# A change to a kernel

A Trainium2 kernel in Tile. Each change is traced through the code before it is run; then its result is given, and at the end why.

## The inputs

From the reference program:

~~~python
D_MODEL = 1024
BATCH = 1
SEQ = 2048
DEPTH = 2
MEM_LEN = 256
MIX_W = D_MODEL
GROUP_W = MIX_W // 4
N_FOX_HEADS = 4
N_SB_HEADS = 4
N_MLA_HEADS = 4
N_MEM_HEADS = 4
HEAD_DIM = GROUP_W // 4
MLA_Q_RANK = 256
MLA_KV_RANK = 128
MLA_NOPE = HEAD_DIM
MLA_ROPE = 32
MLA_V = GROUP_W // N_MLA_HEADS
ROPE_THETA = 10000.0
BLOCK_Q = 128
LN_EPS = 1e-5
RMS_EPS = 1e-6
FOX_FORGET_BIAS_INIT = 3.0
DEEPNORM_ALPHA = (2 * DEPTH) ** 0.25
DEEPNORM_BETA = (8 * DEPTH) ** -0.25
SPLIT_SIZES = (GROUP_W, GROUP_W, GROUP_W, N_FOX_HEADS,
               GROUP_W, GROUP_W, GROUP_W,
               MLA_Q_RANK, MLA_KV_RANK, MLA_ROPE,
               GROUP_W,
               MIX_W)
IN_COLS = sum(SPLIT_SIZES)
kernel_name = 'hybrid_fox_stickbreak_mla_memory_deepnorm'
_drawn_inputs = setup_inputs
def setup_inputs(seed: int = 0) -> dict:
    key = jax.random.key(seed)
    ks = jax.random.split(key, 18)
    f32 = jnp.float32
    nrm = lambda k, shape: jax.random.normal(k, shape, f32)
    return {
        'x': nrm(ks[0], (BATCH, SEQ, D_MODEL)),
        'mem': nrm(ks[1], (BATCH, MEM_LEN, D_MODEL)),
        'ln_in_g': 1.0 + 0.02 * nrm(ks[2], (D_MODEL,)),
        'ln_in_b': 0.02 * nrm(ks[3], (D_MODEL,)),
        'mem_ln_g': 1.0 + 0.02 * nrm(ks[4], (D_MODEL,)),
        'mem_ln_b': 0.02 * nrm(ks[5], (D_MODEL,)),
        'w_in': nrm(ks[6], (DEPTH, D_MODEL, IN_COLS)) * D_MODEL ** -0.5,
        'b_forget': FOX_FORGET_BIAS_INIT + 0.1 * nrm(ks[7], (DEPTH, N_FOX_HEADS)),
        'mla_q_norm_g': 1.0 + 0.02 * nrm(ks[8], (DEPTH, MLA_Q_RANK)),
        'w_mla_q_up': nrm(ks[9], (DEPTH, MLA_Q_RANK, N_MLA_HEADS * (MLA_NOPE + MLA_ROPE))) * MLA_Q_RANK ** -0.5,
        'mla_kv_norm_g': 1.0 + 0.02 * nrm(ks[10], (DEPTH, MLA_KV_RANK)),
        'w_mla_kv_up': nrm(ks[11], (DEPTH, MLA_KV_RANK, N_MLA_HEADS * (MLA_NOPE + MLA_V))) * MLA_KV_RANK ** -0.5,
        'w_mem_kv': nrm(ks[12], (DEPTH, D_MODEL, 2 * GROUP_W)) * D_MODEL ** -0.5,
        'w_out': nrm(ks[13], (DEPTH, MIX_W, D_MODEL)) * (MIX_W ** -0.5 * DEEPNORM_BETA),
        'ln_g': 1.0 + 0.02 * nrm(ks[14], (DEPTH, D_MODEL)),
        'ln_b': 0.02 * nrm(ks[15], (DEPTH, D_MODEL)),
    }
def setup_inputs(seed=0):
    import zlib
    import numpy as np
    out = dict(_drawn_inputs(seed))
    spreads = {}
    factors = {'mem': 3.798,
     'ln_in_g': 2.77,
     'ln_in_b': 2.906,
     'mem_ln_g': 8.0,
     'mem_ln_b': 8.0,
     'b_forget': 64.0,
     'mla_q_norm_g': 8.0,
     'w_mla_q_up': 3.846,
     'mla_kv_norm_g': 8.0,
     'w_mla_kv_up': 3.198,
     'w_mem_kv': 3.494}
    for name, (base, spread) in spreads.items():
        noise = np.random.default_rng([zlib.crc32(name.encode()), seed]).standard_normal(out[name].shape)
        drawn = base * np.exp(spread * noise) if base else spread * noise
        out[name] = __import__('jax').numpy.asarray(drawn.astype(out[name].dtype))
    for name, factor in factors.items():
        out[name] = (out[name] * factor).astype(out[name].dtype)
    return out
~~~

## The kernel

This version passes the check below. Parts that the changes do not touch are left out, as marked.

~~~python
import math
from contextlib import ExitStack
import concourse.bass as bass
import concourse.tile as tile
from concourse import mybir
from concourse.masks import make_identity
from concourse._compat import with_exitstack
F16 = mybir.dt.float16
BF16 = mybir.dt.bfloat16
F32 = mybir.dt.float32
I32 = mybir.dt.int32
AF = mybir.ActivationFunctionType
ALU = mybir.AluOpType
AX = mybir.AxisListType
D = 1024
S = 2048
DEPTH = 2
MEM = 256
P = 128
KC = D // P
NT = S // P
NCH = S // 512
LN_EPS = 1e-5
RMS_EPS = 1e-6
ALPHA = (2 * DEPTH) ** 0.25
HEAD_SCALE = 0.125
MLA_SCALE = 96.0 ** -0.5
EXPM = 0x7F800000
NEG = -1.0e38
C_Q = {"fox": 0, "sb": 772, "mem": 1956}
C_K = {"fox": 256, "sb": 1028}
C_V = {"fox": 512, "sb": 1284}
C_F, C_CQ, C_KR, C_G = 768, 1540, 1924, 2212
E20 = 2.0 ** -20
LEAST = 2.0 ** -103
NSC = 240
TOP = 2.0 ** 15
LN_TOP = 15.0 * math.log(2.0)
MEM_AT = 1
SCORE_AHEAD = {"fox": 60}
PLAN = [['lat'], ['fox0'], ['fox1'], ['mla0'], ['mla1'], ['mem0', 'sb0'], ['mem1', 'sb1']]
TURNS = {'mem': [1, 1, 1, 0, 0, 1, 0, 0]}
KCOF = {"fox": 0, "sb": 2, "mla": 4, "mem": 6}
@with_exitstack
def hybrid_kernel(ctx: ExitStack, tc: tile.TileContext, x, mem, ln_in_g, ln_in_b, mem_ln_g, mem_ln_b,
                  w_in, b_forget, mla_q_norm_g, w_mla_q_up, mla_kv_norm_g, w_mla_kv_up, w_mem_kv,
                  w_out, ln_g, ln_b, cos_t, sin_t, cs_d, out):
    nc = tc.nc
    x = x[0]
    mem = mem[0]
    out = out[0]
    def pool(name, bufs, space=None):
        if space is None:
            return ctx.enter_context(tc.tile_pool(name=name, bufs=bufs))
        return ctx.enter_context(tc.tile_pool(name=name, bufs=bufs, space=space))
    cp = pool("cp", 1)
    hp = pool("hp", NCH)
    kp = pool("kp", 5)
    vp = pool("vp", 5)
    qp = pool("qp", 2)
    stp = pool("stp", 2)
    rawp = pool("rawp", 5)
    wp = pool("wp", 6)
    ptp = pool("ptp", 2)
    sbp = pool("sbp", 8)
    phl = pool("phl", 3)
    gp = pool("gp", 3)
    op = pool("op", 1)
    smp = pool("smp", 12)
    sm2 = pool("sm2", 2)
    scp = pool("scp", 1)
    ps_s = pool("ps_s", 4, bass.MemoryType.PSUM)
    ps_o = pool("ps_o", 2, bass.MemoryType.PSUM)
    ps_p = pool("ps_p", 2, bass.MemoryType.PSUM)
    dr = pool("dr", 1, bass.MemoryType.DRAM)
    V, A, G, T = nc.vector, nc.scalar, nc.gpsimd, nc.tensor
    dma = nc.sync.dma_start
    dmaT = nc.sync.dma_start_transpose
    uid = [0]
    def nm(s):
        uid[0] += 1
        return f"{s}_{uid[0]}"
    id_bf = cp.tile([P, P], BF16, name="id_bf")
    make_identity(nc, id_bf)
    ones_bf = cp.tile([8, P], BF16, name="ones_bf")
    G.memset(ones_bf, 1.0)
    id_f = cp.tile([P, P], F32, name="id_f")
    make_identity(nc, id_f)
    masks = {}
    for kind, base in (("c", 0), ("s", -1)):
        m = cp.tile([P, P], BF16, name="mask_" + kind)
# ... lines 92 to 94 left out
    sc_all = scp.tile([P, NSC], F32, name="sc_all")
    sc_at = [0]
    def sc_tile(n=1):
        sc_at[0] += n
        assert sc_at[0] <= NSC
        return sc_all[:, sc_at[0] - n:sc_at[0]]
    def pow2(bound, n=1):
        s, u = sc_tile(n), sc_tile(n)
        V.tensor_scalar(s.bitcast(I32), bound.bitcast(I32), EXPM, EXPM, op0=ALU.bitwise_and, op1=ALU.bitwise_xor)
        V.tensor_scalar(u.bitcast(I32), bound.bitcast(I32), EXPM, None, op0=ALU.bitwise_and)
        V.tensor_scalar(u, u, 0.5, None, op0=ALU.mult)
        return s, u
    def to_bound(m):
        V.tensor_scalar(m, m, 2.0 ** -13, LEAST, op0=ALU.mult, op1=ALU.max)
    def absmax(dst, src):
        V.tensor_reduce(dst, src, axis=AX.X, op=ALU.max, apply_absolute_value=True)
    def allmax(m, n):
        e = smp.tile([P, 8], F32, name=nm("am"), tag="am", bufs=4)
        V.tensor_scalar(e[:, :n].bitcast(I32), m[:, :n].bitcast(I32), EXPM, None, op0=ALU.bitwise_and)
        ps = ps_p.tile([P, 512], F32, name=nm("pm"), tag="p")
        T.matmul(ps[0:n, 0:P], e.bitcast(BF16)[:, 1:2 * n:2], id_bf, start=True, stop=True)
        t = smp.tile([8, 2], F32, name=nm("at"), tag="at", bufs=4)
        V.tensor_reduce(t[0:n, 0:1], ps[0:n, 0:P], axis=AX.X, op=ALU.max)
        d = smp.tile([8, 8], BF16, name=nm("ad"), tag="ad", bufs=4)
        V.tensor_scalar(d[0:n, 0:n], id_bf[0:n, 0:n], t[0:n, 0:1], None, op0=ALU.mult)
        T.matmul(ps[:, P:P + n], ones_bf[0:n, :], d[0:n, 0:n], start=True, stop=True)
        return ps[:, P:P + n]
    def split(hi, lo, src, s, eng=0):
        A.activation(hi, src, AF.Copy, scale=s)
        V.scalar_tensor_tensor(lo, src, s, hi, op0=ALU.mult, op1=ALU.subtract)
    def raw_tile():
        return rawp.tile([P, 512], F32, name=nm("raw"), tag="raw")
    def wprep(groups, extra=None):
        m = smp.tile([P, 8], F32, name=nm("wm"), tag="wm", bufs=4)
        t = smp.tile([P, 2], F32, name=nm("wt"), tag="wt", bufs=4)
        raws, at = [], 0
        for g, (srcs, _) in enumerate(groups):
            own = []
            for j, src in enumerate(srcs):
                for a in range(2):
                    r = raw_tile()
                    dma(r.rearrange("p (k n) -> p k n", n=P), src[a * 512:(a + 1) * 512].rearrange("(k p) n -> p k n", p=P))
                    absmax(m[:, at:at + 1], r)
                    at += 1
                    own.append(r)
            n = 2 * len(srcs)
            V.tensor_reduce(t[:, g:g + 1], m[:, at - n:at], axis=AX.X, op=ALU.max)
            raws.append(own)
        n = len(groups)
        if extra:
            extra(t[:, n:n + 1])
            n += 1
        to_bound(t[:, :n])
        ss, us = pow2(allmax(t, n), n)
        out = []
        for g, (srcs, dst) in enumerate(groups):
            res, s = [], ss[:, g:g + 1]
            for j in range(len(srcs)):
                if dst is None:
                    w = wp.tile([P, 2, KC, P], F16, name=nm("w"), tag="w")
                    res.append(w)
                for a in range(2):
                    rv = raws[g][2 * j + a].rearrange("p (k n) -> p k n", n=P)
                    if dst is None:
                        split(w[:, 0, a * 4:a * 4 + 4], w[:, 1, a * 4:a * 4 + 4], rv, s)
                    else:
                        his, los = dst(j, 0, a), dst(j, 1, a)
                        c = 4 // len(his)
                        for i in range(len(his)):
                            split(his[i], los[i], rv[:, i * c:(i + 1) * c], s)
            out.append((res, s, us[:, g:g + 1]))
        if extra:
            out.append((ss[:, n - 1:n], us[:, n - 1:n]))
        return out
    def bound_gb(g, b, f):
        m = smp.tile([P, 8], F32, name=nm("gb"), tag="gb", bufs=4)
        absmax(m[:, 0:1], g)
        if b is None:
            V.tensor_scalar(m[:, 2:3], m[:, 0:1], f * 2.0 ** -13, LEAST, op0=ALU.mult, op1=ALU.max)
        else:
            absmax(m[:, 1:2], b)
            V.tensor_scalar(m[:, 2:3], m[:, 0:1], m[:, 1:2], f, op0=ALU.add, op1=ALU.mult)
            to_bound(m[:, 2:3])
        return pow2(m[:, 2:3])
    def rsqrt(v, n, pool=False):
        y = smp.tile([P, 8], F32, name=nm("ry"), tag="ry", bufs=4)[:, :n]
        t = smp.tile([P, 8], F32, name=nm("rt"), tag="rt", bufs=4)[:, :n]
        A.activation(y, v, AF.Sqrt)
        V.reciprocal(y, y)
        if pool:
            G.tensor_tensor(t, y, v, op=ALU.mult)
            G.tensor_tensor(t, t, y, op=ALU.mult)
            G.tensor_scalar(t, t, -0.5, 1.5, op0=ALU.mult, op1=ALU.add)
            G.tensor_tensor(v, t, y, op=ALU.mult)
            return
        V.tensor_tensor(t, y, v, op=ALU.mult)
        V.scalar_tensor_tensor(t, t, -0.5, y, op0=ALU.mult, op1=ALU.mult)
        V.scalar_tensor_tensor(v, t, 1.5, y, op0=ALU.add, op1=ALU.mult)
    def granule(name, shape=(P, 1024), dt=F32):
        return sbp.tile(list(shape), dt, name=nm(name), tag="sb")
    def load_gb(g, b, scaled=True):
        t = [granule("gb"), granule("gb")]
        for a, row in zip(t, (g, b)):
            dma(a, row.partition_broadcast(P))
        if not scaled:
            return t, None, None
        s, u = bound_gb(t[0], t[1], 32.0)
        for a in t:
            V.tensor_scalar(a, a, s, None, op0=ALU.mult)
        return t, s, u
    def layer_norm(xs, gb, spread=(), pool=False):
        n = len(xs)
        mv = smp.tile([P, 2, 4], F32, name=nm("mv"), tag="mv", bufs=4)
        for t, xt in enumerate(xs):
            st = sm2.tile([P, 2, 6], F32, name=nm("bst"), tag="bst")
            xv = xt.rearrange("p (a f) -> p a f", a=2)
            for a in range(2):
                V.bn_stats(st[:, a], xv[:, a])
            V.bn_aggr(mv[:, :, t], st)
        V.tensor_scalar(mv[:, 1, :n], mv[:, 1, :n], LN_EPS, None, op0=ALU.add)
        rsqrt(mv[:, 1, :n], n, pool)
        for t, xt in enumerate(xs):
            V.scalar_tensor_tensor(xt, xt, mv[:, 0, t:t + 1], gb[0], op0=ALU.subtract, op1=ALU.mult)
            if t in spread:
                A.activation(xt, xt, AF.Copy, scale=mv[:, 1, t:t + 1])
                G.tensor_tensor(xt, xt, gb[1], op=ALU.add)
            else:
                V.scalar_tensor_tensor(xt, xt, mv[:, 1, t:t + 1], gb[1], op0=ALU.mult, op1=ALU.add)
    def to_T(xt, dst, pool_lo):
        hi, lo, both = hl_tile(D)
        A.copy(hi, xt)
        (G if pool_lo else V).tensor_tensor(lo, xt, hi, op=ALU.subtract)
        dmaT(dst, both)
    def mm3(ps, lw, rw, first=True, last=True):
        n = len(lw)
        for k in range(n):
            (lh, ll), (rh, rl) = lw[k], rw[k]
            T.matmul(ps, lh, rh, start=(first and k == 0), stop=False)
            T.matmul(ps, lh, rl, start=False, stop=False)
            T.matmul(ps, ll, rh, start=False, stop=(last and k == n - 1))
    def stack(ps, s, dst, n=512):
        for h in range(2):
            src = ps[h * 64:(h + 1) * 64, :n]
            sh = s if isinstance(s, float) else s[h * 64:(h + 1) * 64]
            A.activation(dst[0:64, h, :n], src, AF.Copy, scale=sh)
            V.scalar_tensor_tensor(dst[64:128, h, :n], src, sh, dst[0:64, h, :n], op0=ALU.mult, op1=ALU.subtract)
    def q_stack(ps, s, dst):
        stack(ps, s, dst[:, :, 0])
        dma(dst[0:64, :, 1], dst[64:128, :, 0])
        dma(dst[64:128, :, 1], dst[0:64, :, 0])
    def wops(w):
        return [(w[:, 0, k], w[:, 1, k]) for k in range(KC)]
    memTd = dr.tile([P, 2, KC, MEM], F16, name="memTd")
    def mem_prologue():
        at = sc_at[0]
        gb, s, u = load_gb(mem_ln_g, mem_ln_b)
        sc_at[0] = at
        V.tensor_copy(mem_su[0], s)
        V.tensor_copy(mem_su[1], u)
        mt2 = ptp.tile([P, 2, KC, MEM], F16, name=nm("memT"), tag="pt")
        for t in range(2):
            xt = granule("mx")
            dma(xt, mem[t * P:(t + 1) * P])
            layer_norm([xt], gb)
            to_T(xt, mt2[:, :, :, t * P:(t + 1) * P], True)
        dma(memTd, mt2)
    def s_tile():
        return ps_s.tile([P, 512], F32, name=nm("s"), tag="s")
    def scores(kind, h, i, b, qs, ks, qr, kr):
# ... lines 264 to 266 left out
        parts = []
        with tc.high_priority(offset=SCORE_AHEAD.get(kind, 0)):
            for o in range(0, n, 512):
                c, m = 2 * b + o // 512, min(512, n - o)
                ps = s_tile()
                diag = c == i // 4
                for v in range(npass):
# ... lines 274 to 276 left out
                    else:
                        T.matmul(ps[:, :m], qr[:, h, j * P:(j + 1) * P], kr[:, c * 4:c * 4 + m // P, :], start=False, stop=last)
                if diag:
                    T.matmul(ps[:, m - P:m], id_bf, masks["s" if kind == "sb" else "c"], start=False, stop=True)
                parts.append((ps, o, m))
        return parts, n
    def pcol(pt, a, k, kb, j0):
        c1 = 16 + a * kb[1] + k
        if j0:
            return pt[:, c1, :]
        c0 = a * kb[0] + k
        return pt[:, c0:c1 + 1:c1 - c0, :]
    def hl_tile(n):
        t = phl.tile([P, 2048], F16, name=nm("hl"), tag="phl")
        return t[:, :n], t[:, n:2 * n], t[:, :2 * n]
    def emit_T(both, n, pt, j):
        dmaT(pt[:, 16 * j:16 * j + 2 * (n // P), :], both)
    def softmax_tiles(kind, h, g, qs, ks, qr, kr, fb, sc, nsc, su):
        sm = smp.tile([P, 2, 8], F32, name=nm("sm"), tag="sm", bufs=8)
        nb = g // 4 + 1
        at, n_ = [[], []], [0, 0]
        for j in range(2):
            for b in range(nb):
                parts, n = scores(kind, h, 2 * g + j, b, qs, ks, qr, kr)
                t = granule("sb")[:, :n]
                for ps, o, m in parts:
                    mx = sm[:, j, 4 + n_[j]:5 + n_[j]]
                    n_[j] += 1
                    if kind == "fox":
                        V.tensor_tensor_reduce(t[:, o:o + m], ps[:, :m], fb[b][:, o:o + m], 1.0, -3.0e38, ALU.add, ALU.max, mx)
                    else:
                        V.tensor_scalar(t[:, o:o + m], ps[:, :m], 1.0, None, op0=ALU.mult, op1=ALU.max, accum_out=mx)
                at[j].append(t)
        top = sm[:, :, 4:5]
        if n_[0] > 1:
            top = sm[:, :, 0:1]
            V.tensor_reduce(top, sm[:, :, 4:4 + n_[0]], axis=AX.X, op=ALU.max)
        V.tensor_scalar(sm[:, :, 2:3], top, nsc, LN_TOP, op0=ALU.mult, op1=ALU.add)
        col = h * 4 + 2 * (g % 2)
        for j in range(2):
            for b, t in enumerate(at[j]):
                A.activation(t, t, AF.Exp, scale=sc, bias=sm[:, j, 2:3], accum_out=su[:, b, col + j:col + j + 1])
        def half(b, pt):
            for j in range(2):
                t = at[j][b]
                n = min(1024, (2 * g + j + 1) * P - 1024 * b)
                hi, lo, both = hl_tile(n)
                A.copy(hi, t)
                G.tensor_tensor(lo, t, hi, op=ALU.subtract)
                emit_T(both, n, pt, j)
        return half
    def stick_tile(h, i, j, qs, ks, sc, nsc):
        carry = [None]
        def half(b, pt):
            parts, n = scores("sb", h, i, b, qs, ks, None, None)
            keep, w = granule("kp")[:, :n], granule("sg")[:, :n]
            for ps, o, m in parts:
                A.activation(keep[:, o:o + m], ps[:, :m], AF.Sigmoid, scale=nsc)
                A.activation(w[:, o:o + m], ps[:, :m], AF.Sigmoid, scale=sc)
            cy = TOP if carry[0] is None else carry[0]
            V.tensor_tensor_scan(keep[:, ::-1], keep[:, ::-1], keep[:, ::-1], cy, op0=ALU.mult, op1=ALU.bypass)
            G.tensor_scalar(w[:, n - 1:n], w[:, n - 1:n], cy, 1.0, op0=ALU.mult, op1=ALU.mult)
            G.tensor_tensor(w[:, :n - 1], w[:, :n - 1], keep[:, 1:n], op=ALU.mult)
            if b:
                ct = smp.tile([P, 8], F32, name=nm("cy"), tag="cy", bufs=8)
                V.tensor_copy(ct[:, 0:1], keep[:, 0:1])
                carry[0] = ct[:, 0:1]
            hi, lo, both = hl_tile(n)
            A.copy(hi, w)
            V.tensor_tensor(lo, w, hi, op=ALU.subtract)
            emit_T(both, n, pt, j)
        return half
    def gate_sig(w, u, c, hops_c):
        ps = ps_s.tile([P, 512], F32, name=nm("pg"), tag="s")
        mm3(ps, wops(w), hops_c)
        sg = gp.tile([P, 512], F32, name=nm("sg"), tag="sg")
        A.activation(sg, ps, AF.Sigmoid, scale=u)
        V.scalar_tensor_tensor(sg, ps, 2.0 ** -50, sg, op0=ALU.mult, op1=ALU.mult)
        return sg
    def gate_tanh(w, u2, c, hops_c):
        ps = ps_s.tile([P, 512], F32, name=nm("pg"), tag="s")
        mm3(ps, wops(w), hops_c)
        sg = gp.tile([P, 512], F32, name=nm("sg"), tag="sg")
        A.activation(sg, ps, AF.Tanh, scale=u2)
        V.scalar_tensor_tensor(sg, sg, 1.0, ps, op0=ALU.add, op1=ALU.mult)
        return sg
    def norm_gate(sg, su, nb):
        if nb == 2:
            V.tensor_tensor(su[:, 0], su[:, 0], su[:, 1], op=ALU.add)
        V.reciprocal(su[:, 0], su[:, 0])
        rx = stp.tile([P, 4, 2, 64], F32, name=nm("rx"), tag="hilo")
        A.activation(rx, su[:, 0].rearrange("p (h t o) -> p t h o", h=2, o=1).broadcast_to([P, 4, 2, 64]),
                     AF.Copy, scale=2.0 ** -36)
        rb = ps_o.tile([P, 512], F32, name=nm("rb"), tag="o")
        for t in range(4):
            T.transpose(rb[:, t * P:(t + 1) * P], rx[:, t].rearrange("p h d -> p (h d)"), id_f)
        V.tensor_tensor(sg, sg, rb, op=ALU.mult)
    def half_sum(o, og, h):
        own, other = (o[h * 64:(h + 1) * 64], o[64 - h * 64:128 - h * 64])
        dst = og[h * 64:(h + 1) * 64]
        A.copy(dst, other)
        V.tensor_tensor(dst, own, dst, op=ALU.add)
    def emit_g(og, sg, dst):
        G.tensor_tensor(og, og, sg, op=ALU.mult)
        for u in range(2):
            src = og[:, u * 256:(u + 1) * 256]
            gh = op.tile([P, 2, 256], F16, name=nm("gh"), tag="gh")
            A.copy(gh[:, 0], src)
            G.tensor_tensor(gh[:, 1], src, gh[:, 0], op=ALU.subtract)
            dma(dst[:, :, u * 256:(u + 1) * 256], gh)
    def layer(l, hT, s_h, u_h, ah):
        gd = dr.tile([KC, P, 2, S], F16, name=f"gd{l}")
        fds = dr.tile([2, 2, S], F32, name=f"fds{l}")
        ctd = dr.tile([NCH, P, 3, 2, 512], F16, name=f"ctd{l}")
        krd = dr.tile([P, NT, P], F16, name=f"krd{l}")
        fd = dr.tile([4, S], F32, name=f"fd{l}")
        fld = dr.tile([4, S], F32, name=f"fld{l}")
        U_G = sc_tile(8)
        W = w_in[l]
        info = {}
        def hops(c, kcs=range(KC)):
            return [(hT[c][:, 0, k, :], hT[c][:, 1, k, :]) for k in kcs]
        def htile(c, t):
            return [(hT[c][:, 0, k, t * P:(t + 1) * P], hT[c][:, 1, k, t * P:(t + 1) * P]) for k in range(KC)]
        def S_of(s, u, s_x, u_x):
            S_, U_ = sc_tile(), sc_tile()
            V.tensor_scalar(S_, s, s_x, E20, op0=ALU.mult, op1=ALU.mult)
            V.tensor_scalar(U_, u, u_x, 2.0 ** 20, op0=ALU.mult, op1=ALU.mult)
            return S_, U_
        def latent():
# ... lines 407 to 414 left out
            for k in range(0, KC, 2):
                for a in range(2):
                    if k < 4:
                        if k % 4 == 0:
                            w4 = wp.tile([P, 4, 512], F16, name=nm("w"), tag="w")
                            for i in range(0, 4, 2):
                                wl[k + i, a] = w4[:, i:i + 2, :420]
                    else:
                        w2 = (kp, vp)[a].tile([P, 2, 512], F16, name=nm("w"), tag="kv"[a])
                        wl[k, a] = w2[:, :, :420]
            def lat_w(o):
                return lambda j, a, b: [wl[k, a][:, :, o + j * P:o + (j + 1) * P] for k in range(4 * b, 4 * b + 4, 2)]
# ... lines 427 to 440 left out
            V.tensor_scalar(u_f, u4, u_h, None, op0=ALU.mult)
            info["lat"] = (s_cq, u_cq, s_ck, u_ck, S_kr, U_kr)
            yield
            for c in range(NCH):
                raws = [granule("craw", (P, 2, 384)) for _ in range(2)]
                raw = [raws[t // 2][:, t % 2] for t in range(4)]
                kf = op.tile([P, 4, 36], F32, name=nm("kf"), tag="kf", bufs=2)
                ss = smp.tile([P, 8], F32, name=nm("ss"), tag="ss", bufs=4)
                for t in range(4):
                    ps = ps_s.tile([P, 512], F32, name=nm("pl"), tag="s")
                    for o, e in (((0, 256), (256, 420)) if l == 0 and c == 0 else ((0, 420),)):
                        mm3(ps[:, o:e], htile(c, t), [(a[:, o:e], b2[:, o:e]) for a, b2 in lops])
                    A.copy(raw[t], ps[:, :384])
                    A.copy(kf[:, t], ps[:, 384:420])
                    junk = stp.tile([P, 256], F32, name=nm("junk"), tag="hilo")
                    A.activation(junk, ps[:, 0:256], AF.Square, scale=uu[:, 0:1], accum_out=ss[:, 2 * t:2 * t + 1])
# ... lines 457 to 464 left out
                cT = ptp.tile([P, 3, 2, 512], F16, name=nm("cT"), tag="pt")
                for t in range(4):
# ... lines 467 to 470 left out
                    hl = phl.tile([P, 3, 2, P], F16, name=nm("chl"), tag="phl")
# ... lines 472 to 477 left out
                kt = phl.tile([P, 4, P], F16, name=nm("krt"), tag="phl")
                x1, x2 = kf[:, :, 0:16], kf[:, :, 16:32]
                cst = op.tile([P, 2, 4, 16], F32, name=nm("cst"), tag="gh")
                dma(cst[:, 0], cos_t[:, 4 * c:4 * c + 4])
                dma(cst[:, 1], sin_t[:, 4 * c:4 * c + 4])
                cb, sb_ = cst[:, 0], cst[:, 1]
                rt = stp.tile([P, 4, 4, 16], F32, name=nm("rrt"), tag="hilo")
                V.tensor_tensor(rt[:, :, 0], x1, cb, op=ALU.mult)
                V.tensor_tensor(rt[:, :, 1], x2, sb_, op=ALU.mult)
                V.tensor_tensor(rt[:, :, 2], x1, sb_, op=ALU.mult)
                V.tensor_tensor(rt[:, :, 3], x2, cb, op=ALU.mult)
                V.tensor_tensor(rt[:, :, 0], rt[:, :, 0], rt[:, :, 1], op=ALU.subtract)
                V.tensor_tensor(rt[:, :, 1], rt[:, :, 2], rt[:, :, 3], op=ALU.add)
                rr = rt[:, :, 0:2].rearrange("p t a d -> p t (a d)")
                A.activation(kt[:, :, 0:32], rr, AF.Copy, scale=E20)
                V.scalar_tensor_tensor(kt[:, :, 64:96], rr, E20, kt[:, :, 0:32], op0=ALU.mult, op1=ALU.subtract)
                V.tensor_copy(kt[:, :, 32:64], kt[:, :, 0:32])
                V.tensor_copy(kt[:, :, 96:128], kt[:, :, 64:96])
                krT = phl.tile([P, 4, P], F16, name=nm("krT"), tag="phl")
                dmaT(krT, kt.rearrange("p t d -> p (t d)"))
                dma(krd[:, 4 * c:4 * c + 4], krT)
                pf = ps_s.tile([P, 512], F32, name=nm("pf"), tag="s")
                for t in range(4):
                    T.transpose(pf[0:4, t * P:(t + 1) * P], kf[:, t, 32:36], id_f)
                fl = stp.tile([4, 512], F32, name=nm("fl"), tag="hilo")
                A.activation(fl, pf[0:4], AF.Copy, scale=u_f[0:4])
                dma(fld[:, c * 512:(c + 1) * 512], fl)
                yield
        def mla_up(p):
# ... lines 507 to 512 left out
            m = smp.tile([P, 8], F32, name=nm("wm"), tag="wm", bufs=4)
# ... lines 514 to 517 left out
            w = wp.tile([P, 2048], F16, name=nm("w"), tag="w")
# ... lines 519 to 540 left out
        def mla_chunk(c, wq, wk, a_n, a_r, qs):
            cT = []
            for b in range(3):
                t = raw_tile().bitcast(F16).rearrange("p (a s) -> p a s", a=2)
                dma(t, ctd[c, :, b])
                cT.append((t[:, 0], t[:, 1]))
            ps = ps_p.tile([P, 512], F32, name=nm("pk"), tag="p")
            mm3(ps, [(wk[:, 0, 0], wk[:, 1, 0])], cT[2:])
            kst = kp.tile([P, 2, 512], F16, name=nm("k"), tag="k")
            stack(ps, E20, kst)
            ps = ps_p.tile([P, 512], F32, name=nm("pq"), tag="p")
# ... lines 552 to 555 left out
            ps = ps_p.tile([P, 512], F32, name=nm("pr"), tag="p")
            mm3(ps, [(wq[:, 0, k, 128:256], wq[:, 1, k, 128:256]) for k in range(2)], cT[:2])
            V.tensor_tensor(cs, ps, cs, op=ALU.mult)
            rr = stp.tile([64, 512], F32, name=nm("rr"), tag="hilo")
            V.tensor_tensor(rr, cs[0:64], cs[64:128], op=ALU.add)
            qr = wp.tile([P, 2, 512], F16, name=nm("qr"), tag="w")
# ... lines 562 to 567 left out
            ps = ps_p.tile([P, 512], F32, name=nm("pv"), tag="p")
# ... lines 569 to 572 left out
        def v_evac(ps):
            vt = vp.tile([P, 4, 2, P], F16, name=nm("v"), tag="v")
            src = ps.rearrange("p (a d) -> p a d", d=64)
            dv = vt.rearrange("p t h d -> p (t h) d")
            A.activation(dv[:, :, 0:64], src, AF.Copy, scale=E20)
            V.scalar_tensor_tensor(dv[:, :, 64:128], src, E20, dv[:, :, 0:64], op0=ALU.mult, op1=ALU.subtract)
            return vt
        def forget():
            f_all = ptp.tile([4, S], F32, name=nm("fall"), tag="pt")
            dma(f_all, fld)
            bf = scp.tile([4, 1], F32, name=nm("bf"), tag=nm("bf"))
            dma(bf, b_forget[l].rearrange("(h o) -> h o", o=1))
            A.activation(f_all, f_all, AF.Identity, bias=bf)
            t = ptp.tile([4, S], F32, name=nm("ft"), tag="pt")
            A.activation(t, f_all, AF.Abs)
            A.activation(t, t, AF.Exp, scale=-1.0)
            A.activation(t, t, AF.Ln, bias=1.0)
            V.scalar_tensor_tensor(f_all, f_all, 0.0, t, op0=ALU.min, op1=ALU.subtract)
            V.tensor_tensor_scan(f_all, f_all, f_all, 0.0, op0=ALU.add, op1=ALU.bypass)
            dma(fd, f_all)
        U_V = [None] * KC
        u_g8 = sc_tile(8)
        pending = []
        def flush():
            while pending:
                pending.pop(0)()
        def gate_src(kc):
            return [W[:, C_G + kc * P:C_G + (kc + 1) * P]], None
        def gate_w(kc, made):
            (w,), s, u = made
            V.tensor_scalar(u_g8[:, kc:kc + 1], u, u_h, None, op0=ALU.mult)
            u2 = sc_tile()
            V.tensor_scalar(u2, u_g8[:, kc:kc + 1], 0.5, None, op0=ALU.mult)
            return w, u2
        def pair(kind, p):
# ... lines 608 to 615 left out
            else:
                if kind == "mem":
                    srck, srcv = w_mem_kv[l][:, p * P:(p + 1) * P], w_mem_kv[l][:, 256 + p * P:256 + (p + 1) * P]
                    sx, ux = mem_su
# ... lines 620 to 633 left out
            if kind == "fox":
# ... lines 635 to 638 left out
                f2 = stp.tile([32, P], F32, name=nm("f2"), tag="hilo")
# ... lines 640 to 642 left out
            if kind == "mem":
# ... lines 644 to 647 left out
                ps = ps_s.tile([P, 512], F32, name=nm("pk"), tag="s")
                mm3(ps[:, :MEM], wops(wk), mo)
                km = kp.tile([P, 2, 512], F16, name=nm("k"), tag="k")
                stack(ps, E20, km, MEM)
                vm = vp.tile([P, 4, 2, P], F16, name=nm("v"), tag="v")
                ps = ps_s.tile([P, 512], F32, name=nm("pv"), tag="s")
# ... lines 654 to 659 left out
            wg, u2 = gate_w(kc, gate_made)
            yield
            for c in range(NCH):
                qs = qp.tile([P, 2, 2, 512], F16, name=nm("q"), tag="q")
                qr = None
                if kind == "mla":
                    kst, qr, vt = mla_chunk(c, wq, wk, a_n, a_r, qs)
                    ks.append(kst)
                    vs.append(vt)
                else:
                    if kind != "mem":
                        ps = ps_p.tile([P, 512], F32, name=nm("pk"), tag="p")
                        mm3(ps, wops(wk), hops(c))
                        kst = kp.tile([P, 2, 512], F16, name=nm("k"), tag="k")
                        stack(ps, E20, kst)
                        ks.append(kst)
                    ps = ps_p.tile([P, 512], F32, name=nm("pq"), tag="p")
                    mm3(ps, wops(wq), hops(c))
                    q_stack(ps, E20, qs)
                    if kind != "mem":
                        ps = ps_p.tile([P, 512], F32, name=nm("pv"), tag="p")
                        for t in range(4):
                            mm3(ps[:, t * P:(t + 1) * P], htile(c, t), wops(wv))
                        vs.append(v_evac(ps))
                if kind == "sb":
                    sg = gate_sig(wg, u_g8[:, kc:kc + 1], c, hops(c))
                else:
                    sg = gate_tanh(wg, u2, c, hops(c))
                flush()
                og = op.tile([P, 512], F32, name=nm("og"), tag="og", bufs=2)
                su = None
                if kind != "sb":
                    su = smp.tile([P, 2, 8], F32, name=nm("su"), tag="su", bufs=4)
                for h in range(2):
                    o = ps_o.tile([P, 512], F32, name=nm("o"), tag="o")
                    if kind == "mem":
                        sm = sm2.tile([P, 8], F32, name=nm("smm"), tag="smm")
# ... lines 697 to 702 left out
                        for u in range(2):
                            psv = pss[u].rearrange("p (j k) -> p j k", j=2)
                            V.tensor_reduce(sm[:, 2 * u:2 * u + 2], psv, axis=AX.X, op=ALU.max)
                            V.tensor_scalar(sm[:, 4 + 2 * u:6 + 2 * u], sm[:, 2 * u:2 * u + 2], nsc, LN_TOP,
                                            op0=ALU.mult, op1=ALU.add)
                            for j in range(2 * u, 2 * u + 2):
                                A.activation(pe[:, j], psv[:, j % 2], AF.Exp, scale=sc, bias=sm[:, 4 + j:5 + j],
                                             accum_out=su[:, 0, h * 4 + j:h * 4 + j + 1])
                        hl = phl.tile([P, 2, 4, MEM], F16, name=nm("hl"), tag="phl")
                        A.copy(hl[:, 0], pe)
                        G.tensor_tensor(hl[:, 1], pe, hl[:, 0], op=ALU.subtract)
                        pt = granule("pt", (P, 2, 4, 2, P), F16)
                        dmaT(pt.rearrange("p a j k q -> p (a j k) q"), hl.rearrange("p a j n -> p (a j n)"))
                        for n, (a, k) in enumerate(((0, 0), (1, 0), (1, 1), (0, 1))):
                            r0, r1 = (64 * k, 64 * k + 64) if a else (0, 128)
                            T.matmul(o[r0:r1], vm[:, k, h, 0:r1 - r0], pt[:, a, :, k, :], start=(n == 0), stop=(n == 3))
                        half_sum(o, og, h)
                        continue
                    fb = []
                    if kind == "fox":
                        for b in range(c // 2 + 1):
                            n = min(1024, (c + 1) * 512 - 1024 * b)
                            f = granule("fb")
                            dma(f[:, :n], fds[p, h:h + 1, b * 1024:b * 1024 + n].partition_broadcast(P))
                            fb.append(f)
                    for g in (2 * c, 2 * c + 1):
                        nb = (2 * g + 1) // 8 + 1
                        halves = []
                        if kind == "sb":
                            for j in range(2):
                                halves.append(stick_tile(h, 2 * g + j, j, qs, ks, sc, nsc))
                        else:
                            halves.append(softmax_tiles(kind, h, g, qs, ks, qr, kr, fb, sc, nsc, su))
                        nk = 2 * g + 2
                        oc = (g % 2) * 256
                        bs = list(range(nb - 1, -1, -1)) if kind == "sb" else list(range(nb))
                        seq = []
                        for b in bs:
                            kk = range(8 * b, min(nk, 8 * b + 8))
                            seq.append([(1, k) for k in kk] + [(0, k) for k in kk])
                        full = (0, 8 * bs[0])
                        seq[0].remove(full)
                        seq[0].insert(0, full)
                        total, n = sum(len(q) for q in seq), 0
                        for b, sq in zip(bs, seq):
                            pt = ptp.tile([P, 32, P], F16, name=nm("pt"), tag="pt")
# ... lines 749 to 752 left out
                                j0 = 0 if k <= 2 * g else 1
                                r0, r1 = (64 * (k % 2), 64 * (k % 2) + 64) if a else (0, 128)
                                n += 1
                                T.matmul(o[r0:r1, oc + j0 * P:oc + 256], vs[k // 4][:, k % 4, h, 0:r1 - r0],
                                         pcol(pt, a, k % 8, kb, j0),
                                         start=(n == 1), stop=(n == total))
                    half_sum(o, og, h)
                def epilogue(c=c, og=og, sg=sg, su=su):
                    if su is not None:
                        norm_gate(sg, su, 2 if kind != "mem" and c >= 2 else 1)
                    emit_g(og, sg, gd[kc, :, :, c * 512:(c + 1) * 512])
                pending.append(epilogue)
                yield
        def out_proj():
            mx = smp.tile([P, 2, 8], F32, name=nm("wmx"), tag="wmx", bufs=1)
            for k in range(KC):
                for a in range(2):
                    r = raw_tile()
                    dma(r, w_out[l][k * P:(k + 1) * P, a * 512:(a + 1) * 512])
                    absmax(mx[:, a, k:k + 1], r)
            V.tensor_tensor(mx[:, 0], mx[:, 0], mx[:, 1], op=ALU.max)
            yield
            for kc in range(KC):
                V.tensor_scalar(U_G[:, kc:kc + 1], U_V[kc], u_g8[:, kc:kc + 1], 2.0 ** 35, op0=ALU.mult, op1=ALU.mult)
# ... lines 777 to 783 left out
            for k in range(KC):
                if k < 4:
                    if k % 2 == 0:
                        w2 = ptp.tile([P, 2, 2, D], F16, name=nm("wo"), tag="pt")
# ... lines 788 to 790 left out
                for a in range(2):
                    r = raw_tile()
                    dma(r, w_out[l][k * P:(k + 1) * P, a * 512:(a + 1) * 512])
                    split(w[:, 0, a * 512:(a + 1) * 512], w[:, 1, a * 512:(a + 1) * 512], r, fk[:, k:k + 1])
                wo.append(w)
            last = l == DEPTH - 1
            if last:
                gb = load_gb(ln_g[l], ln_b[l], False)[0]
                info["out"] = None
            else:
                o_at, sc_at[0] = sc_at[0], 16
                gb, s_n, u_n = load_gb(ln_g[l], ln_b[l])
                al = alpha_of(u_n)
                assert sc_at[0] <= 32
                sc_at[0] = o_at
                hTn = [None] * NCH
                ahn = dr.tile([S, D], F32, name=f"ah{l + 1}")
                info["out"] = (hTn, s_n, u_n, ahn)
            yield
            def load_gc(c2):
                gc = []
                for a in range(2):
                    for u in range(2):
                        t = (kp, vp)[u].tile([P, 4, 256], F16, name=nm("gc"), tag="kv"[u])
                        dma(t, gd[u * 4:u * 4 + 4, :, a, c2 * 256:(c2 + 1) * 256].rearrange("k p t -> p k t"))
                        gc.append(t)
                return gc[:2], gc[2:]
            for c2 in range(NT // 2):
                gc, ys = load_gc(c2), []
                for t in range(2):
# ... lines 821 to 823 left out
                    for n in range(2):
# ... lines 825 to 831 left out
                        V.scalar_tensor_tensor(yv, ps, u_o, yv, op0=ALU.mult, op1=ALU.add)
                    ys.append(yt)
                    if last:
                        layer_norm([yt], gb)
                        dma(out[ts_, :], yt)
                if not last:
                    layer_norm(ys, gb)
                    for t in range(2):
                        start_h(ys[t], 2 * c2 + t, hTn, pool_lo=True)
                if not last:
                    for t in range(2):
                        finish_h(ys[t], 2 * c2 + t, al, ahn)
                if c2 % 2:
                    yield
        proj = out_proj()
        def start(gi):
            gens = [latent() if g == "lat" else pair(g[:-1], int(g[-1])) for g in PLAN[gi]]
            final = gi == len(PLAN) - 1
            if final:
                next(proj)
            for g in gens:
                next(g)
            return gens
        norm = input_norm() if l == 0 else None
        if norm:
            next(norm)
        coming = start(0)
        for gi in range(len(PLAN)):
            gens, coming = coming, None
            turns = TURNS.get(PLAN[gi][0][:-1], list(range(len(gens))) * NCH)
            for at, g in enumerate(turns):
                if norm:
                    next(norm, None)
                next(gens[g])
            if gi + 1 < len(PLAN) and coming is None:
                coming = start(gi + 1)
            if l == 0 and gi == MEM_AT:
                mem_prologue()
        next(proj)
        flush()
        for _ in proj:
            pass
        return info["out"]
    def alpha_of(u):
        al = sc_tile()
        V.tensor_scalar(al, u, ALPHA, None, op0=ALU.mult)
        return al
    def start_h(yt, tt, hTn, pool_lo=False):
        c, j = tt // 4, tt % 4
        if j == 0:
            hTn[c] = hp.tile([P, 2, KC, 512], F16, name=nm("hT"), tag="hT")
        to_T(yt, hTn[c][:, :, :, j * P:(j + 1) * P], pool_lo)
    def finish_h(yt, tt, al, ahn):
        A.activation(yt, yt, AF.Copy, scale=al)
        dma(ahn[tt * P:(tt + 1) * P, :], yt)
    gb_in, s_h, u_h = load_gb(ln_in_g, ln_in_b)
    al_in = alpha_of(u_h)
    mem_su = (sc_tile(), sc_tile())
    hT = [None] * NCH
    ah = dr.tile([S, D], F32, name="ah0")
    def input_norm():
        for c in range(NCH):
            for t2 in range(2 * c, 2 * c + 2):
                xs = [granule("xt") for _ in range(2)]
                for t in range(2):
                    dma(xs[t], x[(2 * t2 + t) * P:(2 * t2 + t + 1) * P, :])
                layer_norm(xs, gb_in, (1,), True)
                for t in range(2):
                    start_h(xs[t], 2 * t2 + t, hT, pool_lo=True)
                for t in range(2):
                    finish_h(xs[t], 2 * t2 + t, al_in, ah)
            yield
    for l in range(DEPTH):
        sc_at[0] = 32
# ... lines 906 to 908 left out
_INS = ['x', 'mem', 'ln_in_g', 'ln_in_b', 'mem_ln_g', 'mem_ln_b', 'w_in', 'b_forget', 'mla_q_norm_g',
        'w_mla_q_up', 'mla_kv_norm_g', 'w_mla_kv_up', 'w_mem_kv', 'w_out', 'ln_g', 'ln_b']
_OUTS = [((1, 2048, 1024), 'float32')]
def _rope_tables():
    import numpy as np
    half = 16
    inv = (10000.0 ** (-np.arange(half) / half)).astype(np.float32)
    ang = np.arange(S, dtype=np.float32)[:, None] * inv[None, :]
    cos = np.cos(ang.astype(np.float64)).astype(np.float32)
    sin = np.sin(ang.astype(np.float64)).astype(np.float32)
    tok = lambda a: np.ascontiguousarray(a.reshape(NT, P, half).transpose(1, 0, 2))
    c2 = np.concatenate([cos, cos], axis=1).T
    s2 = np.concatenate([-sin, sin], axis=1).T
    return tok(cos), tok(sin), np.ascontiguousarray(np.concatenate([c2, c2, s2, s2], axis=0))
def kernel(**inputs):
# ... lines 924 to 932 left out
    for name, a in named:
        arrays[name] = a
        args.append(nc.dram_tensor(name, a.shape, _mybir.dt.from_np(a.dtype), kind="ExternalInput").ap())
    for i, (shape, dtype) in enumerate(_OUTS):
        dt = _mybir.dt.from_np(_np.dtype(dtype))
        args.append(nc.dram_tensor(f"out_{i}_dram", shape, dt, kind="ExternalOutput").ap())
# ... lines 939 to 944 left out
~~~

## The check

Each version is built for the chip and then run in the instruction-level simulator with its race detector on. The run must end, and the outputs must be finite and agree with the reference within bounds. A version can fail by a data race, a semaphore race, a deadlock, NaN or inf, wrong values, a read of memory that it has not written, or a refusal by the build. The simulator fills memory that was never written with NaN and refuses most reads of bytes that still belong to an earlier tile. Tile gives a tile its slot at its first write; tiles of one tag take their slots in the order in which the code first writes them, while other ready work may be reordered; a deadlock over slots is found when the kernel is built.

## Change 1, to the kernel above

~~~diff
--- before.py
+++ after.py
@@ -39,7 +39,7 @@
 MEM_AT = 1
 SCORE_AHEAD = {"fox": 60}
 PLAN = [['lat'], ['fox0'], ['fox1'], ['mla0'], ['mla1'], ['mem0', 'sb0'], ['mem1', 'sb1']]
-TURNS = {'mem': [1, 1, 1, 0, 0, 1, 0, 0]}
+TURNS = {'mem': [1] * 10 + [1, 1, 1, 0] + [1, 1, 0] * 3 + [1] + [1, 0] * 8}
 KCOF = {"fox": 0, "sb": 2, "mla": 4, "mem": 6}
 @with_exitstack
 def hybrid_kernel(ctx: ExitStack, tc: tile.TileContext, x, mem, ln_in_g, ln_in_b, mem_ln_g, mem_ln_b,
@@ -62,9 +62,9 @@
     rawp = pool("rawp", 5)
     wp = pool("wp", 6)
     ptp = pool("ptp", 2)
-    sbp = pool("sbp", 8)
+    sbp = pool("sbp", 9)
     phl = pool("phl", 3)
-    gp = pool("gp", 3)
+    gp = pool("gp", 2)
     op = pool("op", 1)
     smp = pool("smp", 12)
     sm2 = pool("sm2", 2)
@@ -109,13 +109,13 @@
     def absmax(dst, src):
         V.tensor_reduce(dst, src, axis=AX.X, op=ALU.max, apply_absolute_value=True)
     def allmax(m, n):
-        e = smp.tile([P, 8], F32, name=nm("am"), tag="am", bufs=4)
+        e = smp.tile([P, 8], F32, name=nm("am"), tag="am", bufs=2)
         V.tensor_scalar(e[:, :n].bitcast(I32), m[:, :n].bitcast(I32), EXPM, None, op0=ALU.bitwise_and)
         ps = ps_p.tile([P, 512], F32, name=nm("pm"), tag="p")
         T.matmul(ps[0:n, 0:P], e.bitcast(BF16)[:, 1:2 * n:2], id_bf, start=True, stop=True)
-        t = smp.tile([8, 2], F32, name=nm("at"), tag="at", bufs=4)
+        t = smp.tile([8, 2], F32, name=nm("at"), tag="at", bufs=2)
         V.tensor_reduce(t[0:n, 0:1], ps[0:n, 0:P], axis=AX.X, op=ALU.max)
-        d = smp.tile([8, 8], BF16, name=nm("ad"), tag="ad", bufs=4)
+        d = smp.tile([8, 8], BF16, name=nm("ad"), tag="ad", bufs=2)
         V.tensor_scalar(d[0:n, 0:n], id_bf[0:n, 0:n], t[0:n, 0:1], None, op0=ALU.mult)
         T.matmul(ps[:, P:P + n], ones_bf[0:n, :], d[0:n, 0:n], start=True, stop=True)
         return ps[:, P:P + n]
@@ -126,7 +126,7 @@
         return rawp.tile([P, 512], F32, name=nm("raw"), tag="raw")
     def wprep(groups, extra=None):
         m = smp.tile([P, 8], F32, name=nm("wm"), tag="wm", bufs=4)
-        t = smp.tile([P, 2], F32, name=nm("wt"), tag="wt", bufs=4)
+        t = smp.tile([P, 2], F32, name=nm("wt"), tag="wt", bufs=2)
         raws, at = [], 0
         for g, (srcs, _) in enumerate(groups):
             own = []
@@ -167,7 +167,7 @@
             out.append((ss[:, n - 1:n], us[:, n - 1:n]))
         return out
     def bound_gb(g, b, f):
-        m = smp.tile([P, 8], F32, name=nm("gb"), tag="gb", bufs=4)
+        m = smp.tile([P, 8], F32, name=nm("gb"), tag="gb", bufs=2)
         absmax(m[:, 0:1], g)
         if b is None:
             V.tensor_scalar(m[:, 2:3], m[:, 0:1], f * 2.0 ** -13, LEAST, op0=ALU.mult, op1=ALU.max)
@@ -177,8 +177,8 @@
             to_bound(m[:, 2:3])
         return pow2(m[:, 2:3])
     def rsqrt(v, n, pool=False):
-        y = smp.tile([P, 8], F32, name=nm("ry"), tag="ry", bufs=4)[:, :n]
-        t = smp.tile([P, 8], F32, name=nm("rt"), tag="rt", bufs=4)[:, :n]
+        y = smp.tile([P, 8], F32, name=nm("ry"), tag="ry", bufs=2)[:, :n]
+        t = smp.tile([P, 8], F32, name=nm("rt"), tag="rt", bufs=2)[:, :n]
         A.activation(y, v, AF.Sqrt)
         V.reciprocal(y, y)
         if pool:
@@ -204,7 +204,7 @@
         return t, s, u
     def layer_norm(xs, gb, spread=(), pool=False):
         n = len(xs)
-        mv = smp.tile([P, 2, 4], F32, name=nm("mv"), tag="mv", bufs=4)
+        mv = smp.tile([P, 2, 4], F32, name=nm("mv"), tag="mv", bufs=2)
         for t, xt in enumerate(xs):
             st = sm2.tile([P, 2, 6], F32, name=nm("bst"), tag="bst")
             xv = xt.rearrange("p (a f) -> p a f", a=2)
@@ -292,7 +292,7 @@
     def emit_T(both, n, pt, j):
         dmaT(pt[:, 16 * j:16 * j + 2 * (n // P), :], both)
     def softmax_tiles(kind, h, g, qs, ks, qr, kr, fb, sc, nsc, su):
-        sm = smp.tile([P, 2, 8], F32, name=nm("sm"), tag="sm", bufs=8)
+        sm = smp.tile([P, 2, 8], F32, name=nm("sm"), tag="sm", bufs=6)
         nb = g // 4 + 1
         at, n_ = [[], []], [0, 0]
         for j in range(2):
@@ -338,7 +338,7 @@
             G.tensor_scalar(w[:, n - 1:n], w[:, n - 1:n], cy, 1.0, op0=ALU.mult, op1=ALU.mult)
             G.tensor_tensor(w[:, :n - 1], w[:, :n - 1], keep[:, 1:n], op=ALU.mult)
             if b:
-                ct = smp.tile([P, 8], F32, name=nm("cy"), tag="cy", bufs=8)
+                ct = smp.tile([P, 8], F32, name=nm("cy"), tag="cy", bufs=4)
                 V.tensor_copy(ct[:, 0:1], keep[:, 0:1])
                 carry[0] = ct[:, 0:1]
             hi, lo, both = hl_tile(n)
@@ -444,7 +444,7 @@
             for c in range(NCH):
                 raws = [granule("craw", (P, 2, 384)) for _ in range(2)]
                 raw = [raws[t // 2][:, t % 2] for t in range(4)]
-                kf = op.tile([P, 4, 36], F32, name=nm("kf"), tag="kf", bufs=2)
+                kf = op.tile([P, 4, 36], F32, name=nm("kf"), tag="kf", bufs=1)
                 ss = smp.tile([P, 8], F32, name=nm("ss"), tag="ss", bufs=4)
                 for t in range(4):
                     ps = ps_s.tile([P, 512], F32, name=nm("pl"), tag="s")
@@ -592,10 +592,10 @@
             dma(fd, f_all)
         U_V = [None] * KC
         u_g8 = sc_tile(8)
-        pending = []
-        def flush():
-            while pending:
-                pending.pop(0)()
+        pending = {}
+        def flush(at):
+            while pending.get(at):
+                pending[at].pop(0)()
         def gate_src(kc):
             return [W[:, C_G + kc * P:C_G + (kc + 1) * P]], None
         def gate_w(kc, made):
@@ -685,7 +685,8 @@
                     sg = gate_sig(wg, u_g8[:, kc:kc + 1], c, hops(c))
                 else:
                     sg = gate_tanh(wg, u2, c, hops(c))
-                flush()
+                yield
+                flush(kind == "mem")
                 og = op.tile([P, 512], F32, name=nm("og"), tag="og", bufs=2)
                 su = None
                 if kind != "sb":
@@ -717,6 +718,7 @@
                             r0, r1 = (64 * k, 64 * k + 64) if a else (0, 128)
                             T.matmul(o[r0:r1], vm[:, k, h, 0:r1 - r0], pt[:, a, :, k, :], start=(n == 0), stop=(n == 3))
                         half_sum(o, og, h)
+                        yield
                         continue
                     fb = []
                     if kind == "fox":
@@ -756,13 +758,14 @@
                                 T.matmul(o[r0:r1, oc + j0 * P:oc + 256], vs[k // 4][:, k % 4, h, 0:r1 - r0],
                                          pcol(pt, a, k % 8, kb, j0),
                                          start=(n == 1), stop=(n == total))
-                    half_sum(o, og, h)
+                            if (g, b) == (2 * c + 1, bs[-1]):
+                                half_sum(o, og, h)
+                            yield
                 def epilogue(c=c, og=og, sg=sg, su=su):
                     if su is not None:
                         norm_gate(sg, su, 2 if kind != "mem" and c >= 2 else 1)
                     emit_g(og, sg, gd[kc, :, :, c * 512:(c + 1) * 512])
-                pending.append(epilogue)
-                yield
+                pending.setdefault(kind == "mem", []).append(epilogue)
         def out_proj():
             mx = smp.tile([P, 2, 8], F32, name=nm("wmx"), tag="wmx", bufs=1)
             for k in range(KC):
@@ -858,17 +861,23 @@
         coming = start(0)
         for gi in range(len(PLAN)):
             gens, coming = coming, None
-            turns = TURNS.get(PLAN[gi][0][:-1], list(range(len(gens))) * NCH)
-            for at, g in enumerate(turns):
-                if norm:
+            if norm:
+                for _ in range(NCH):
                     next(norm, None)
-                next(gens[g])
+                    next(gens[0])
+            turns = TURNS.get(PLAN[gi][0][:-1])
+            for g in turns or []:
+                next(gens[g], None)
+            for g in gens:
+                for _ in g:
+                    pass
             if gi + 1 < len(PLAN) and coming is None:
                 coming = start(gi + 1)
             if l == 0 and gi == MEM_AT:
                 mem_prologue()
         next(proj)
-        flush()
+        for at in (False, True):
+            flush(at)
         for _ in proj:
             pass
         return info["out"]
~~~

### Trace

1. The hunks, in the diff's order.
 - `TURNS['mem']` becomes a 40-entry list (0 = mem generator, 1 = sb generator).
 - `sbp` goes 8 to 9 buffers (tag `sb`). `gp` goes 3 to 2 (tag `sg`).
 - In `smp`, tags `am`, `at`, `ad`, `wt`, `gb`, `ry`, `rt` and `mv` go 4 to 2, `sm` 8 to 6 and `cy` 8 to 4. In `op`, `kf` goes 2 to 1.
 - `pending` becomes a dict keyed by `kind == "mem"`, and `flush(at)` takes the key.
 - `pair` gets a `yield` after the gate, one after each mem head, and one after each `(g, b)` block. `half_sum` moves into the last block. The yield per chunk goes.
 - The driver: in layer 0, `NCH` steps of `next(norm, None)` and `next(gens[0])` for each group, then the turns, then a drain of every generator. The end flushes both keys.

2. Space. `sbp` grows by one granule, 1024 x 4 = 4096 bytes. `gp` shrinks by 512 x 4 = 2048 bytes, and `kf` by 576 bytes. The small tags shrink by a few hundred bytes more. Net growth is under 2 KiB. Some allocations are in left-out lines, so no total can be formed.

3. Small tags: is a tile held across two newer ones?
 - `allmax` uses `e`, `t` and `d` within one call. `rsqrt` uses `y` and `t` within one call. `mv` ends inside `layer_norm`.
 - `wt` ends at `allmax(t, n)`.
 - `gb` ends at `pow2(m[:, 2:3])`.
 - `kf` at one buffer: chunk c ends with the transposes of `kf[:, t, 32:36]`, which come before the next chunk's `A.copy(kf[:, t], ...)`.
 - `cy`: `carry[0]` of tiles j = 0 and j = 1 is read by the next half. That is two alive, with four slots.
 - `sm`: each tile is read only inside `softmax_tiles`. These close.

4. Moved `half_sum`. The condition `(g, b) == (2 * c + 1, bs[-1])` is met once per head. For sb, `bs` is descending, so `bs[-1]` is 0. For softmax, `bs[-1] = nb - 1`. In both cases it is the last block of the head, after the matmul loop. The values are unchanged.

5. Yields per generator.
 - sb: with `nb = (2 * g + 1) // 8 + 1`, chunks 0 and 1 have 1 + 4 = 5 yields. Chunks 2 and 3 have 1 + 8 = 9. The total is 28.
 - mem: 1 + 2 = 3 per chunk, 12 in total.
 - The list holds 28 ones and 12 zeros, so it fits both exactly when both start at the beginning.
 - Layer 1 (`norm` is None). After ten sb steps, chunks 0 and 1 are done. `sg_s2` is then written, two blocks follow, and then comes `sg_m0`. `sg_s1` was released by the flush in step 12. Later, `sg_m1` needs `sg_s2` or `sg_m0` released, and the epilogue of s2 is `emit_g` alone. It needs neither m1 nor s3. No cycle is found here.

6. Layer 0: is the `if norm:` branch taken only for the latent group? `norm = input_norm() if l == 0 else None` is never reset, and an exhausted generator object is still true. So `next(gens[0])` runs four times in every group of layer 0. For `lat` that is its four chunks, each after the norm of its own chunk. For fox and mla the drain does the rest. For group 5, `gens[0]` is mem0.

7. Group 5, layer 0, by hand. The pending list under key False holds the epilogue of mla1 chunk 3, called a3. It holds `sg_a3` and `og_a3`.
 - mem step 1: gate, `sg_m0` takes the second `sg` slot.
 - Steps 2 and 3: heads 0 and 1. `og_m0` takes the second `og` slot.
 - Step 4: `pending.setdefault(kind == "mem", []).append(epilogue)` queues epilogue m0. The chunk-1 gate then asks for `sg_m1`.
 - Turns `[1] * 10 + [1, 1, 1, 0]`: sb takes 13 steps before mem steps again. These are gate s0, `flush(False)` (epilogue a3) with the four blocks of s0, gate s1, epilogue s0 with the four blocks of s1, gate s2, and epilogue s1 with two blocks of s2.
 - Only then does mem step 5 run `flush(True)`, which emits epilogue m0.

8. Slots of tag `sg` (two). The order of first writes is a3, m0, m1, s0, s1, s2. Epilogue a3 frees one slot, and m1 takes it. `sg_s0` then needs `sg_m0` or `sg_m1` free. The last access to `sg_m0` is in epilogue m0, and that to `sg_m1` is in epilogue m1, later still. So the write of `sg_s0` waits for epilogue m0.

9. Can epilogue m0 be scheduled ahead, since other ready work may be reordered? Its `norm_gate` takes `rb = ps_o.tile(..., tag="o")`, and tiles of tag `o` are first written in code order. Ahead of `rb_m0` stand the `o` tiles of s0h0, s0h1, s1h0, s1h1 and s2h0, in two slots.
 - `o_s0h0` and `o_s0h1` are drained by `half_sum` into `og_s0`, which has the slot a3 left.
 - `o_s1h0` must be drained into `og_s1`. The tag `og` has two slots, held by `og_m0` (until epilogue m0) and `og_s0` (until epilogue s0).
 - Epilogue s0 executes `G.tensor_tensor(og, og, sg)` with `sg_s0`, which is the blocked tile of step 8.
 - So `og_s1` cannot be written. `o_s1h0` and `o_s1h1` fill both `o` slots, `o_s2h0` cannot be first written, and `rb_m0` behind it cannot either.

10. The circle: `sg_s0` waits for epilogue m0. That waits for `rb_m0`, which stands behind `o_s2h0`. `o_s2h0` waits for the `half_sum` of s1h0, and that for `og_s1`. `og_s1` waits for epilogue s0 or m0, and epilogue s0 waits for `sg_s0`. Each edge is data or slot order, so engine timing cannot break it. The left-out lines of `scores` do not release `sg`, `og` or `o` tiles, whose printed uses suffice.

11. Remaining places. `flush(False)` and `flush(True)` before the projection cover both keys, and `gd` is complete before `load_gc`. `kp` and `vp` hold four sb chunks and one mem tile in five slots. `qp`: m1 holds one slot and the sb chunks rotate in the other, each finished before the next is written. No further fault shows.

12. Weighing. Values, operands and space show nothing. The layer-0 branch pushes mem four steps ahead, while the turn list assumes it has not started. With two `sg`, two `og` and two `o` slots this closes a cycle that holds on every schedule. The forecast is a deadlock over slots, found when the kernel is built.

Verdict before the run: it deadlocks (chance of passing: 6 in 100).

### Result

The version deadlocked.

~~~text
DeadlockException: Deadlock detected!
Tile raw_2006_11659 (needed by I-11660, InstDMACopy from kernel.py::136) is waiting for a slot of tag 'raw' of pool 'rawp' (bufs=5); all of that tag's slots are held by raw_1993_11617, raw_1994_11620, raw_1995_11624, raw_1996_11627, raw_2005_11656.
Tile sg_1595_9338 (needed by I-9339, InstActivation from kernel.py::353) is waiting for a slot of tag 'sg' of pool 'gp' (bufs=2); all of that tag's slots are held by sg_1567_9022, sg_1587_9148.
Tile og_1649_9714 (needed by I-9826, InstTensorCopy from kernel.py::377) is waiting for a slot of tag 'og' of pool 'op' (bufs=2); all of that tag's slots are held by og_1568_9025, og_1600_9360.
Tile o_1707_10141 (needed by I-10177, InstMatmult from kernel.py::758) is waiting for a slot of tag 'o' of pool 'ps_o' (bufs=2); all of that tag's slots are held by o_1650_9715, o_1673_9828.
Tile pt_1743_10288 (needed by I-10305, InstDmaTransposeAnt from kernel.py::293) is waiting for a slot of tag 'pt' of pool 'ptp' (bufs=2); all of that tag's slots are held by pt_1708_10142, pt_1719_10181.
Tile hl_1764_10366 (needed by I-10367, InstTensorCopy from kernel.py::345) is waiting for a slot of tag 'phl' of pool 'phl' (bufs=3); all of that tag's slots are held by hl_1748_10302, hl_1753_10319, hl_1759_10347.
Tile q_1834_10727 (needed by I-10783, InstActivation from kernel.py::239) is waiting for a slot of tag 'q' of pool 'qp' (bufs=2); all of that tag's slots are held by q_1696_9941, q_1795_10515.
Tile s_1779_10439 (needed by I-10440, InstMatmult from kernel.py::276) is waiting for a slot of tag 's' of pool 'ps_s' (bufs=4); all of that tag's slots are held by pg_1594_9313, pg_1645_9677, pg_1702_10103, s_1774_10422.
Tile pm_1998_11634 (needed by I-11635, InstMatmult from kernel.py::115) is waiting for a slot of tag 'p' of pool 'ps_p' (bufs=2); all of that tag's slots are held by pq_1837_10758, pq_1878_11073.
[cut]
~~~

## Trying a fix

Steps 6 to 10 found this. The second, third and fourth message lines show `sg_1595_9338`, `og_1649_9714` and `o_1707_10141` waiting on two-slot tags, the circle of step 10. A repair can limit the `NCH` forced steps to the latent group, so `TURNS` starts both generators fresh.

~~~diff
--- before.py
+++ after.py
@@ -866,4 +866,5 @@
                     next(norm, None)
                     next(gens[0])
+                norm = None
             turns = TURNS.get(PLAN[gi][0][:-1])
             for g in turns or []:
~~~

After the latent group `norm` is None, so layer 0 takes the same 28 sb and 12 mem turns as layer 1. Then `sg_m0` is first written after epilogue s1, and each later `sg`, `og` and `o` tile finds a slot whose release stands ahead of it. Two epilogues now cross from group 5 to 6: s3 needs no `rb`, and m3 finds an `o` slot. Space is unchanged. The left-out lines remain the risk. Chance of passing: 86 in 100.

The patched version passed the check.

The run confirms that building and simulating finish with no deadlock in either layer; the patched version was not run on a chip. The patch cures the fault and gives up only mem's early start in layer 0. "a slot whose release stands ahead of it" is false: `sg_m1` waits for epilogue s2, emitted later. The waits cited stand in the second to fourth `Tile` lines. No run tested each shrunken buffer alone.

## Why change 1 failed

Tiles of one tag are first written in code order, so an epilogue that frees a slot must not need a tile standing behind one that waits for that slot. The rule comes from the check's setting. Before the change, each `next(norm, None)` only accompanied a scheduled step, so a `norm` left true forced no extra step. `gp` had `bufs=3`, and one `pending` list was flushed by whichever generator came next.

On a chip. The build stops while the instructions are being ordered, so no program exists and nothing reaches a chip.

The trace in hindsight. The forecast was right, and by the real cause. Steps 6 to 10 decided it and hold, with step 6 (`norm` stays true) as the key. Step 9's list leaves out the `rb` of the mla1 epilogue, which stands first and is not blocked. The wait on `rb` is not in the printed message; that edge comes from the code. The failing run could not settle step 5's finding of no cycle in layer 1, but the patched version passed with the same turn list in both layers, which bears it out. Step 2 formed no total because of left-out lines; the pass shows that the tiles fit.

To carry over. When deferred epilogues are split into separate queues and buffers are cut, list the first writes per tag in emission order for each layer's real driver path, including leftover flags such as `norm`. Then check that no epilogue's own tile stands behind a tile that waits for that epilogue.
